# A change to a kernel

A Trainium2 kernel in raw Bass. Each change is traced through the code before it is run; then its result is given, and at the end why.

## The inputs

From the reference program:

~~~python
D_MODEL = 1024
BATCH = 1
SEQ = 512
DEPTH = 1
GRID_W = 64
N_MEM = 256
D_HYENA = 512
HYENA_GROUPS = 8
HYENA_ORDER = 2
SHORT_CONV = 3
FILTER_BANDS = 16
FILTER_EMB = 1 + 2 * FILTER_BANDS
FILTER_FF = 64
DECAY_TARGET = 1e-2
FAST_DECAY_PCT = 0.3
SLOW_DECAY_PCT = 1.5
N_Q_HEADS = 8
N_KV_HEADS = 2
HEAD_DIM = 64
D_ATTN = N_Q_HEADS * HEAD_DIM
D_KV = N_KV_HEADS * HEAD_DIM
Q_BLOCK = 128
ROPE_THETA = 10000.0
D_MIX = D_HYENA + D_ATTN
D_IN = (HYENA_ORDER + 1) * D_HYENA + D_ATTN + 2 * D_KV
MEM_HEADS = 4
MEM_HEAD_DIM = 128
D_MEM_ATTN = MEM_HEADS * MEM_HEAD_DIM
N_GROUPS = 4
EXPERTS_PER_GROUP = 4
N_EXPERTS = N_GROUPS * EXPERTS_PER_GROUP
TOP_K = 2
D_EXPERT = 512
EPS = 1e-6
kernel_name = 'hybrid_hyena_gqa_hmoe_encoder'
~~~

The reference program's inputs, by name, type and shape:

~~~text
x: float32 [1, 512, 1024]
mem: float32 [1, 256, 1024]
norm_mix: float32 [1, 1024]
w_in: float32 [1, 1024, 2304]
hyena_short_w: float32 [1, 3, 1536]
hyena_short_b: float32 [1, 1536]
filt_w1: float32 [1, 33, 64]
filt_b1: float32 [1, 64]
filt_w2: float32 [1, 64, 64]
filt_b2: float32 [1, 64]
filt_w3: float32 [1, 64, 2048]
filt_sin_freq: float32 [1, 2, 64]
hyena_skip: float32 [1, 2, 512]
attn_q_norm: float32 [1, 64]
attn_k_norm: float32 [1, 64]
out_norm_hyena: float32 [1, 512]
out_norm_attn: float32 [1, 512]
w_out: float32 [1, 1024, 1024]
norm_xattn: float32 [1, 1024]
norm_mem: float32 [1, 1024]
w_q_mem: float32 [1, 1024, 512]
w_k_mem: float32 [1, 1024, 512]
w_v_mem: float32 [1, 1024, 512]
mem_q_norm: float32 [1, 128]
mem_k_norm: float32 [1, 128]
w_o_mem: float32 [1, 512, 1024]
norm_moe: float32 [1, 1024]
w_router_grp: float32 [1, 1024, 4]
b_router_grp: float32 [1, 4]
w_router_exp: float32 [1, 1024, 16]
b_router_exp: float32 [1, 16]
w_gate: float32 [1, 16, 1024, 512]
w_up: float32 [1, 16, 1024, 512]
w_down: float32 [1, 16, 512, 1024]
~~~

## The kernel

This version passes the check below. Parts that the changes do not touch are left out, as marked.

~~~python
from contextlib import ExitStack
import numpy as np
import concourse.bass as bass
from concourse import mybir
F32 = mybir.dt.float32
F32R = mybir.dt.float32r
I32 = mybir.dt.int32
ALU = mybir.AluOpType
ACT = mybir.ActivationFunctionType
AX = mybir.AxisListType
P = 128
T, D = 512, 1024
TT, KT = T // P, D // P
NM = 256
MT = NM // P
CH = 512
CT = CH // P
HALF = T // 2
NQ, NKV, HD = 8, 2, 64
MH, MHD = 4, 128
# ... lines 21 to 24 left out
EPS = 1e-6
# ... lines 26 to 37 left out
for _name, _n in (("norm_mix", KT), ("norm_xattn", KT), ("norm_mem", KT), ("norm_moe", KT),
                  ("short_w", 3 * 12), ("short_b", 12), ("skip", 2 * CT), ("hyena_norm", CT),
                  ("attn_norm", CT), ("b1", 1), ("b2", 1), ("freq", 2), ("gmq", 1), ("not_first", 1), ("spare", 1), ("token", TT)):
    COLS[_name] = _at
    _at += _n
NCOLS = _at
ROWS = {}
_at = 0
for _name, _n in (("gq", HD), ("gk", HD), ("gmq", MHD), ("gmk", MHD), ("b_router", NG + NE),
                  ("first4", 4), ("expert", NE), ("extra", 8)):
# ... lines 48 to 59 stand in the diff
    jobs = [("mlp", 0)] + [("memT", j) for j in range(KT // 2)] + [("mlp", 1)]
    def filt(o, tiles):
        return [("filt", o, t, way) for t in tiles for way in range(2)]
    def spec(o, f):
        return [("spec", o, f, c) for c in range(4)]
    jobs += [("hT", 0, k) for k in range(KT)] + [("mk", j) for j in range(MT)] + filt(0, range(4))
# ... lines 66 to 69 left out
    for o in range(2):
        jobs += ([("zT", o, k) for k in range(4)] if o else []) + [("fwd", o, f, c) for f in range(2) for c in range(4)]
        jobs += [("u", c) for c in range(8, 12)] if o == 0 else [(key, i) for key in ("q", "kv") for i in range(TT)]
        jobs += [("inv", o, c) for c in range(CT)]
    jobs += [("kT", 0), ("kT", 1), ("qT", 0), ("qT", 1)]
    n = TT * NQ
    jobs += [("S", s) for s in range(AHEAD)]
    for s in range(-2, n):
        if s >= 0 and s % TT == 1:
            jobs += [("O", s // TT)]
        if s + 2 + AHEAD < n:
            jobs += [("S", s + 2 + AHEAD)]
        if s + 2 < n:
            jobs += [("PT", s + 2)]
        if s in OT_STEPS:
            jobs += [("OT", OT_STEPS.index(s))]
        if s in KT_STEPS:
            jobs += [("kT", 2 + KT_STEPS.index(s))]
        if s in QT_STEPS:
            jobs += [("qT", 2 + QT_STEPS.index(s))]
        if s in HN_STEPS:
            jobs += [("hn", HN_STEPS.index(s))]
        if s in HR_STEPS:
            jobs += [("hr", HR_STEPS.index(s))]
    jobs += [("OT", NQ - 1)]
    jobs += [("yT", k) for k in range(CT)]
# ... lines 96 to 105 left out
    jobs += [("mo", h) for h in range(MH)]
# ... lines 107 to 110 left out
    jobs += [("count",), ("records",), ("gates",)]
    return jobs
def build(nc, a, out, xn_dram, y_dram):
    with ExitStack() as ctx:
        base = nc.sbuf_base + (-nc.sbuf_base) % 64
        used = []
        def at(name, kb, shape, dt=F32):
            return nc.alloc_sbuf_tensor_at(name, shape, dt, offset=base + int(kb * KB))
# ... lines 119 to 160 left out
        q_split = at("q_split", 136, [P, TT, NQ, 2, HD], F32R)
        k_split = at("k_split", 160, [P, TT, NKV, 3, HD], F32R)
        qT = at("qT", 104, [P, NQ, T], F32R)
        kT = at("kT", 88, [P, NKV, 2, T], F32R)
        v_split = at("v_split", 192, [P, TT, NKV, 2, HD], F32R)
        mkT = at("mkT", 168, [P, MH, NM])
        x2 = at("x2", 120, [P, TT, D])
        yT_hi = at("yT_hi", 136, [P, KT, T], F32R)
        yT_lo = at("yT_lo", 64, [P, KT, T], F32R)
        att = at("att", 152, [P, TT, 512])
# ... lines 171 to 174 left out
        inv_wide = at("inv_wide", 176, [P, TT, CT, 2, HD])
# ... lines 176 to 178 left out
        y_sq = at("y_sq", 176, [P, CT, CH])
        xn = at("xn", 136, [P, TT, D])
        mq = at("mq", 152, [P, TT, 512])
        mqT = at("mqT", 160, [P, MH, T])
        mpT = at("mpT", 176, [P, MH, MT, T])
        moT_hi = at("moT_hi", 104, [P, MH, T], F32R)
        moT_lo = at("moT_lo", 112, [P, MH, T], F32R)
# ... lines 186 to 224 left out
        blk = at("blk", 202, [P, P])
        tri = at("tri", 202.5, [P, P])
        small = at("small", 203, [P, 400])
        banks = [ctx.enter_context(nc.psum_tensor(f"bank{b}", [P, 512], F32)) for b in range(8)]
        def sem(name):
            return ctx.enter_context(nc.semaphore(name))
        jobs = psum_jobs()
        number, place, uses = {}, {}, [0] * 8
        turn, first_s = 0, jobs.index(("S", 0))
        tail_s = jobs.index(("yT", 0))
        last_s = max(n for n, j in enumerate(jobs) if j[0] == "PT")
# ... lines 236 to 242 stand in the diff
                number[j] = len(number)
                b = 7
            elif j[0] == "mk":
                number[j] = len(number)
                b = 6 + j[1]
            elif j[:2] == ("hT", 0):
                number[j] = len(number)
                b, turn = j[2] % 6, 0
            elif j[0] == "yT":
                number[j] = len(number)
                b = (6, 7, after[4], after[5])[j[1]]
            elif j[:2] == ("wout", 0):
# ... lines 255 to 257 left out
            else:
                number[j] = len(number)
                span = 6 if first_s <= n <= last_s else 8
# ... lines 261 to 267 left out
        def bank(job):
            return banks[place[job][0]]
        def wait_filled(eng, job):
            eng.wait_ge(filled, number[job] + 1)
        def free(ins, job):
            ins.then_inc(freed[place[job][0]], 1)
        def wait_freed(eng, job):
            eng.wait_ge(freed[place[job][0]], place[job][1] + 1)
# ... lines 276 to 294 left out
        s_z = sem("z_ready")
# ... lines 296 to 299 left out
        s_ms = sem("head_sums_ready")
        s_hrms = sem("head_rms_ready")
# ... lines 302 to 315 left out
        s_ysq = sem("y_square_ready")
# ... lines 317 to 319 left out
        s_att = sem("att_normed")
# ... lines 321 to 340 left out
        dchain, achain, pchain = sem("dve_step"), sem("act_step"), sem("pool_step")
# ... lines 342 to 358 left out
        def count(b, j):
# ... lines 360 to 365 left out
        def row(name):
            lo, hi = ROWS[name]
# ... lines 368 to 405 left out
        splits += [("yT", k) for k in range(CT)] + [("hT", 1, k) for k in range(KT)] + [("mo", h) for h in range(MH)]
# ... lines 407 to 410 left out
        NSEQ = TT * NQ
        def column(s):
            return NQ * (s % TT) + s // TT
        def pair_half(buf, s):
            return buf[:, s // 2 % 2, :, (s % 2) * P:(s % 2 + 1) * P]
        def out_head(h):
            return att[:, :, h * HD:(h + 1) * HD]
# ... lines 418 to 420 left out
        def _(sp_):
# ... lines 422 to 441 left out
            for n, m in ((1, ones), (2, blk), (3, tri)):
# ... lines 443 to 448 left out
            for n in range(NSLOT + 1, len(pieces)):
                load_piece(n)
                if n == last_piece["kv"] + NSLOT:
                    wait_freed(sp_, ("inv", 1, CT - 1))
                    sp_.wait_ge(s_z, 2 * CT)
# ... lines 454 to 460 left out
            wait_freed(sp_, ("mo", MH - 1))
# ... lines 462 to 479 left out
            def expert_load(b, q, c):
                e = sp_.value_load(e_tab[0:1, bass.ds(b, 1)], min_val=0, max_val=NE - 1)
                sp_.wait_ge(s_used, (count(b - 2, 3), count(b - 2, 7), count(b - 1, 11))[c])
# ... lines 483 to 498 left out
        def _(pool):
            steps = [0]
            def link(ins):
                steps[0] += 1
                ins.then_inc(pchain, 1)
                pool.wait_ge(pchain, steps[0])
# ... lines 505 to 513 stand in the diff
                link(pool.tensor_tensor(x3, x3, small[:, 40 + MH * j:44 + MH * j].unsqueeze(2).to_broadcast([P, MH, MHD]), ALU.mult))
                pool.tensor_tensor(x3, x3, row("gmk").unsqueeze(1).to_broadcast([P, MH, MHD]), ALU.mult).then_inc(s_mkn, 1)
            def out_square(h):
                wait_freed(pool, ("OT", h))
                if h >= 2:
                    pool.wait_ge(s_oss, h - 1)
                pool.tensor_tensor(o_sq[:, h % 2], out_head(h), out_head(h), ALU.mult).then_inc(s_osq, 1)
# ... lines 521 to 526 left out
            pool.tensor_copy(inv_wide[:].rearrange("p t c w d -> p (t c w) d"),
                             small[:, 280:312].unsqueeze(2).to_broadcast([P, 8 * TT, HD])).then_inc(s_hwide, 1)
            for h in range(3, NQ):
# ... lines 530 to 541 left out
            def gather(b, q):
                if isinstance(b, int):
                    index = rec_i[:, b:b + 1]
                    if b >= 2:
                        pool.wait_ge(s_t, 2 * b - 2)
                else:
                    index = gather_i[:, q, :]
                    pool.wait_ge(s_t, 2 * b - 2)
                    pool.tensor_copy(index, rec_i[:, bass.ds(b, 1)]).then_inc(s_gi, 1)
                    pool.wait_ge(s_gi, b - 3)
                    pool.sem_inc(waited_pool, 1)
                pool.indirect_dma_start(hg[q][:], None, xn_dram, bass.IndirectOffsetOnAxis(ap=index, axis=0),
# ... lines 554 to 588 left out
        def _(act):
            steps = [0]
            def link(ins):
                steps[0] += 1
                ins.then_inc(achain, 1)
                act.wait_ge(achain, steps[0])
# ... lines 595 to 598 left out
            eps = small[:, 395:396]
            def rms(src, first, n, count):
                for i in range(n):
                    act.activation(fb_flat, src[:, i, :], ACT.Square, accum_out=small[:, first + i:first + i + 1])\
                        .then_inc(s_sq, 1)
                    act.wait_ge(s_sq, count - n + i + 1)
                act.activation(small[:, 16 + first:16 + first + n], small[:, first:first + n], ACT.Sqrt,
                               bias=eps, scale=1.0 / D).then_inc(s_rms, 1)
            act.wait_ge(ld["cols"], 16)
            link(act.activation(eps, col("token"), ACT.Copy, scale=0.0, bias=EPS))
# ... lines 609 to 624 left out
            def head_rms(first, n, width, count, floor=None):
                act.wait_ge(s_ms, count)
                act.activation(small[:, first:first + n], small[:, first:first + n], ACT.Sqrt, bias=eps if floor is None else floor,
                               scale=1.0 / width).then_inc(s_hrms, 1)
            def weight_hi(lo, n):
                for m in range(lo, lo + n):
                    act.wait_ge(ring_ld[ring(m)], 16 * ring_turn(m))
                    if reuses(m):
                        wait_used(act, m - NSLOT)
                    act.activation(w_hi[ring(m)][:], w_raw[ring(m)][:], ACT.Copy).then_inc(s_wh, 1)
            def split_hi(job, dst, scale=1.0):
                wait_filled(act, job)
                act.activation(dst, bank(job)[:], ACT.Copy, scale=scale).then_inc(s_hi, 1)
            def centre_tap(lo):
                for c in range(lo, lo + 4):
                    job = ("u", c)
                    wait_filled(act, job)
                    act.activation(u[:, c, :].rearrange("p (two m) -> p two m", two=2),
                                   bank(job)[:].rearrange("p (m two) -> p two m", two=2), ACT.Identity,
                                   bias=col("short_b", c), scale=col("short_w", 12 + c)).then_inc(s_conv, 1)
            def evac(key, n, dst, scale=None):
                for j in range(n):
# ... lines 647 to 649 left out
                    free(act.activation(out_, bank((key, j))[:, 0:out_.shape[1]], ACT.Copy, scale=by), (key, j))
# ... lines 651 to 662 left out
            for j in range(KT // 2):
                job = ("memT", j)
                wait_filled(act, job)
                for c in range(2):
                    k = 2 * j + c
                    ins = act.activation(memT_hi[:, k, :], bank(job)[:, c * NM:(c + 1) * NM], ACT.Copy, scale=col("norm_mem", k))
                ins.then_inc(s_hi, 1)
            sine(0, a1)
            weight_hi(0, 3)
# ... lines 672 to 677 left out
            weight_hi(3, 1)
# ... lines 679 to 685 left out
            weight_hi(4, 3)
            abs_pair(0, 0)
            abs_pair(0, 1)
            weight_hi(7, 1)
# ... lines 690 to 692 left out
            weight_hi(8, 3)
# ... lines 694 to 698 left out
            weight_hi(11, 1)
            abs_pair(1, 3)
            weight_hi(12, 2)
            centre_tap(0)
            evac_odd(("spec", 1, 0))
            weight_hi(14, 1)
# ... lines 705 to 707 left out
            weight_hi(15, 2)
            act.wait_ge(ld["rows"], 16)
            act.activation(row("gq"), row("gq"), ACT.Copy, scale=HD ** -0.5).then_inc(s_gq, 1)
            weight_hi(17, 1)
            centre_tap(4)
            weight_hi(18, 1)
            evac_odd(("fwd", 0, 0))
            evac_odd(("fwd", 0, 1))
            weight_hi(19, 3)
            centre_tap(8)
            weight_hi(22, 1)
# ... lines 719 to 721 left out
            head_rms(40, MT * MH, MHD, 1)
            weight_hi(23, 3)
            for i in range(TT):
# ... lines 725 to 728 left out
                act.activation(q_sq[:, i, :], bank(job)[:], ACT.Square).then_inc(s_qsq, 1)
                free(act.activation(qkv[:, i, 0:512], bank(job)[:], ACT.Copy), job)
# ... lines 731 to 742 left out
            head_rms(230, TT * NKV, HD, 2)
# ... lines 744 to 746 left out
                ins = act.activation(k_split[:, :, :, w, :], qkv[:, :, 512:640].rearrange("p i (g d) -> p i g d", d=HD), ACT.Copy)
            ins.then_inc(s_khi, 1)
            q_split_hi(3, 5)
            def kT_evac(j):
                wait_filled(act, ("kT", j))
                free(act.activation(kT[:, j // 2, j % 2, :], bank(("kT", j))[:], ACT.Copy), ("kT", j))
# ... lines 753 to 758 stand in the diff
                act.activation(small[:, 280:312], small[:, 280:312], ACT.Sqrt, bias=eps, scale=1.0 / HD).then_inc(s_hroot, 1)
            kT_evac(0)
            kT_evac(1)
            qT_evac(0)
            head_rms(240, TT * NQ, HD, 3)
            act.activation(small[:, 398:399], eps, ACT.Exp)
            qT_evac(1)
            def gqa_exp(s):
                act.wait_ge(s_max, s + 1)
                if s >= NPR:
                    wait_filled(act, ("PT", s - NPR))
                c0 = column(s)
                free(act.activation(pr[:, s % NPR, :], bank(("S", s))[:], ACT.Exp, bias=small[:, 100 + c0:101 + c0],
                                    scale=small[:, 240 + c0:241 + c0],
                                    accum_out=small[:, 140 + c0:141 + c0]), ("S", s))
            def gqa_pt_hi(s):
                wait_filled(act, ("PT", s))
                if s >= NPR:
                    act.wait_ge(s_asq, s // 2 - 1)
                act.activation(pair_half(pT_hi, s), bank(("PT", s))[:].rearrange("p (k n) -> p k n", k=4), ACT.Copy).then_inc(s_phi, 1)
            def out_copy(h):
                act.wait_ge(s_asq, 2 * h + 2)
                if h >= 2:
                    wait_filled(act, ("OT", h - 2))
                free(act.activation(oT[:, h % 2, :], bank(("O", h))[:], ACT.Copy), ("O", h))
            def out_rows(h):
# ... lines 785 to 790 stand in the diff
                gqa_pt_hi(s)
                if s + AHEAD < NSEQ:
                    gqa_exp(s + AHEAD)
                if s % TT == 0 and s > 0:
                    out_copy(s // TT - 1)
                if s - 1 in OT_STEPS:
                    out_rows(OT_STEPS.index(s - 1))
                if s - 1 in KT_STEPS:
# ... lines 799 to 812 stand in the diff
            def tile_norm(first, jobkey, count, i):
                wait_freed(act, (jobkey, 0, i))
                wait_freed(act, (jobkey, 1, i))
                act.activation(fb_flat, x2[:, i, :], ACT.Square, accum_out=small[:, first + i:first + i + 1])\
                    .then_inc(s_sq, 1)
                act.wait_ge(s_sq, count + i + 1)
                act.activation(small[:, 16 + first + i:17 + first + i], small[:, first + i:first + i + 1], ACT.Sqrt,
                               bias=eps, scale=1.0 / D).then_inc(s_rms, 1)
            weight_hi(35, 2)
            for j in range(2):
                wait_filled(act, ("mkT", j))
                free(act.activation(mkT[:, 2 * j:2 * j + 2, :].rearrange("p h m -> p (h m)"), bank(("mkT", j))[:], ACT.Copy),
# ... lines 825 to 829 left out
            weight_hi(37, 2)
            act.wait_ge(s_xn, TT + 2)
            evac("mq", TT, lambda i: mq[:, i, :], 24)
            def mqT_evac(i):
                job = ("mqT", i)
                wait_filled(act, job)
                free(act.activation(mqT[:, :, i * P:(i + 1) * P], bank(job)[:].rearrange("p (h n) -> p h n", h=MH), ACT.Copy,
# ... lines 837 to 843 stand in the diff
            def mem_exp(s):
                i, hp = s // 2, s % 2
                act.wait_ge(s_max, NSEQ + s + 1)
                if s >= NPR:
                    wait_filled(act, ("MPT", s - NPR))
                for c in range(2):
                    ins = act.activation(pr[:, s % NPR, c * NM:(c + 1) * NM], bank(("MS", s))[:, c * NM:(c + 1) * NM], ACT.Exp,
                                         bias=small[:, 180 + 2 * s + c:181 + 2 * s + c],
                                         scale=small[:, 40 + MH * i + 2 * hp + c:41 + MH * i + 2 * hp + c],
                                         accum_out=small[:, 200 + 2 * s + c:201 + 2 * s + c])
                free(ins, ("MS", s))
            def mem_pt(s):
# ... lines 856 to 858 left out
                free(act.activation(mpT[:, 2 * hp:2 * hp + 2, :, i * P:(i + 1) * P],
# ... lines 860 to 866 left out
            weight_hi(39, 3)
            for h in range(MH):
# ... lines 869 to 888 left out
            def hi_part(b, slot_, part, j):
                if not isinstance(b, int) or count(b, j) > NHI:
                    act.wait_ge(s_used, count(b, j) - NHI)
                act.activation(e_hi[buffer(b, j)][:], slot[slot_][:, 1024 * part:1024 * (part + 1)], ACT.Copy).then_inc(s_ehi, 1)
            def hi_parts(b, q, lo, hi):
                for j in range(lo, hi):
                    kind, part = j // 4, j % 4
                    slot_ = 3 * q + kind if kind < 2 else 3 * (1 - q) + 2
                    act.wait_ge(w_ld[slot_], (b - q) * 8 + 16 if kind < 2 else (b + q) * 8)
                    hi_part(b, slot_, part, j)
# ... lines 899 to 907 left out
            def silu(b):
                act.wait_ge(s_used, count(b, 3))
# ... lines 910 to 915 left out
            def out_evac(b, q, used):
                act.wait_ge(s_used, used)
                act.wait_ge(s_meta, b + 1)
                act.activation(eo[q][:, 0:512], banks[5][:], ACT.Copy, scale=meta_g[:, q, :])
                act.activation(eo[q][:, 512:D], banks[6][:], ACT.Copy, scale=meta_g[:, q, :]).then_inc(s_oa, 1)
            def turn(b, q):
# ... lines 922 to 925 left out
                if not isinstance(b, int) or b >= 2:
                    out_evac(b - 2, q, count(b - 1, 11))
# ... lines 928 to 969 left out
        def _(dve):
            steps = [0]
            def link(ins):
                steps[0] += 1
                ins.then_inc(dchain, 1)
                dve.wait_ge(dchain, steps[0])
            def range_reduce(j):
# ... lines 977 to 984 left out
                hi = 6.28125
# ... lines 986 to 990 left out
            def weight_lo(lo, n):
                for m in range(lo, lo + n):
                    dve.wait_ge(s_wh, m + 1)
                    slot_ = ring(m)
                    dve.tensor_tensor(w_lo[slot_][:], w_raw[slot_][:], w_hi[slot_][:].bitcast(F32), ALU.subtract)\
                        .then_inc(s_wl, 1)
            def split_lo(job, dst, hi, scale):
                dve.wait_ge(s_hi, splits.index(job) + 1)
# ... lines 999 to 1002 left out
            for j in range(KT // 2):
                job = ("memT", j)
                dve.wait_ge(s_hi, splits.index(job) + 1)
# ... lines 1006 to 1017 left out
            dve.reciprocal(small[:, 16:18], small[:, 16:18]).then_inc(s_xn, 1)
# ... lines 1019 to 1119 left out
            ins.then_inc(s_ms, 1)
# ... lines 1121 to 1123 left out
            def pointwise(o, f, weights=()):
                if o == 1 and f == 0:
                    wait_filled(dve, ("inv", 0, CT - 1))
# ... lines 1127 to 1157 left out
            def gated(o, c):
                n = CT * o + c
                wait_freed(dve, ("inv", o, c))
                dve.scalar_tensor_tensor(u[:, c, :], u[:, c, :], small[:, 60 + n:61 + n], u[:, CT * (o + 1) + c, :],
                                         ALU.mult, ALU.mult).then_inc(s_z, 1)
            def qk(i):
                return qkv[:, i, 0:640].rearrange("p (h d) -> p h d", d=HD)
            def roped(i, keys_done):
                x3 = qk(i)[:, 0:NQ, :]
                t3 = rope_tmp[:, 0:NQ * HD].rearrange("p (h d) -> p h d", d=HD)
                link(dve.tensor_tensor(x3, x3, row("gq").unsqueeze(1).to_broadcast([P, NQ, HD]), ALU.mult))
                x5 = qkv[:, i, 0:NQ * HD].rearrange("p (h s w d) -> p h s w d", s=2, w=2, d=HD // 4)
                t5 = rope_tmp[:, 0:NQ * HD].rearrange("p (h s w d) -> p h s w d", s=2, w=2, d=HD // 4)
                sn = rope[:, 1, i, :].rearrange("p (s w d) -> p s w d", s=2, w=2)
                for w in range(2):
                    for s in range(2):
                        ins = dve.tensor_tensor(t5[:, :, s, w, :], x5[:, :, s, 1 - w, :],
                                                sn[:, s, w, :].unsqueeze(1).to_broadcast([P, NQ, HD // 4]), ALU.mult)
                link(ins)
                link(dve.tensor_tensor(x3, x3, rope[:, 0, i, :].unsqueeze(1).to_broadcast([P, NQ, HD]), ALU.mult))
# ... lines 1178 to 1180 left out
            weight_lo(19, 1)
            pointwise(0, 1)
            weight_lo(20, 2)
            outer_taps(8)
            for c in range(CT):
# ... lines 1186 to 1188 left out
            weight_lo(22, 1)
            pointwise(1, 0)
            weight_lo(23, 1)
# ... lines 1192 to 1195 left out
            weight_lo(25, 1)
            dve.wait_ge(s_ms, 1)
            def keys_roped():
                x4 = qkv[:, :, NQ * HD:(NQ + NKV) * HD].rearrange("p i (h d) -> p i h d", d=HD)
                x6 = qkv[:, :, NQ * HD:(NQ + NKV) * HD].rearrange("p i (h s w d) -> p i h s w d", s=2, w=2, d=HD // 4)
# ... lines 1201 to 1205 left out
                link(dve.tensor_tensor(x4, x4, inv.unsqueeze(3).to_broadcast([P, TT, NKV, HD]), ALU.mult))
                link(dve.tensor_tensor(x4, x4, row("gk").unsqueeze(1).unsqueeze(1).to_broadcast([P, TT, NKV, HD]), ALU.mult))
                for w in range(2):
                    for s in range(2):
                        ins = dve.tensor_tensor(t6[:, :, :, s, w, :], x6[:, :, :, s, 1 - w, :],
                                                sn[:, :, s, w, :].unsqueeze(2).to_broadcast([P, TT, NKV, HD // 4]), ALU.mult)
                link(ins)
                link(dve.tensor_tensor(x4, x4, cs.unsqueeze(2).to_broadcast([P, TT, NKV, HD]), ALU.mult))
# ... lines 1214 to 1221 left out
            keys = qkv[:, :, NQ * HD:(NQ + NKV) * HD].rearrange("p i (h d) -> p i h d", d=HD)
            sq = rope_tmp[:, 0:512].rearrange("p (i h d) -> p i h d", i=TT, d=HD)
            link(dve.tensor_tensor(sq, keys, keys, ALU.mult))
            dve.tensor_reduce(small[:, 230:238], rope_tmp[:, 0:512].rearrange("p (h d) -> p h d", d=HD), AX.X, ALU.add)\
                .then_inc(s_ms, 1)
            dve.wait_ge(s_ms, 2)
# ... lines 1228 to 1234 left out
            dve.wait_ge(s_hrms, 2)
            link(dve.reciprocal(small[:, 230:238], small[:, 230:238]))
# ... lines 1237 to 1244 left out
            dve.tensor_reduce(small[:, 240:272], q_sq[:].rearrange("p i (h d) -> p (i h) d", d=HD), AX.X, ALU.add).then_inc(s_ms, 1)
            for c in range(CT):
                skipped(1, c)
            dve.wait_ge(s_hrms, 3)
            dve.reciprocal(small[:, 240:272], small[:, 240:272]).then_inc(s_qinv, 1)
            def hyena_inverse():
                dve.wait_ge(s_hroot, 1)
                dve.reciprocal(small[:, 280:312], small[:, 280:312]).then_inc(s_hrec, 1)
            def hyena_norm(c):
                job = ("hr", c)
                wait_filled(dve, job)
                free(dve.scalar_tensor_tensor(u[:, c, :], u[:, c, :], col("hyena_norm", c), bank(job)[:], ALU.mult, ALU.mult), job)
                wait_freed(dve, job)
                in_time = u[:, c, :].rearrange("p (two m) -> p m two", two=2)
                def pairs(ap):
                    return ap.rearrange("p (m two) -> p m two", two=2)
                link(dve.tensor_copy(pairs(yT_hi[:, c, :]), in_time))
                dve.tensor_tensor(pairs(yT_lo[:, c, :]), in_time, pairs(yT_hi[:, c, :].bitcast(F32)), ALU.subtract)\
                    .then_inc(s_yh, 1)
# ... lines 1264 to 1270 stand in the diff
                top = small[:, 100 + c0:101 + c0]
                link(dve.tensor_reduce(top, bank(("S", s))[:], AX.X, ALU.max, negate=True))
                dve.tensor_tensor(top, top, small[:, 240 + c0:241 + c0], ALU.mult).then_inc(s_max, 1)
            def gqa_lo(s):
                job = ("PT", s)
                dve.wait_ge(s_phi, s + 1)
                free(dve.tensor_tensor(pair_half(pT_lo, s), bank(job)[:].rearrange("p (k n) -> p k n", k=4),
                                       pair_half(pT_hi, s).bitcast(F32), ALU.subtract), job)
# ... lines 1279 to 1284 stand in the diff
            dve.wait_ge(s_hrms, 1)
            dve.reciprocal(small[:, 40:48], small[:, 40:48]).then_inc(s_minv, 1)
            dve.wait_ge(s_vhi, 1)
            dve.tensor_tensor(v_split[:, :, :, 1, :], qkv[:, :, 640:768].rearrange("p i (g d) -> p i g d", d=HD),
                              v_split[:, :, :, 0, :].bitcast(F32), ALU.subtract).then_inc(s_vlo, 1)
            for s in range(NSEQ):
                if s + AHEAD + 1 < NSEQ:
                    gqa_max(s + AHEAD + 1)
                gqa_lo(s)
                if GATED_STEP <= s < GATED_STEP + CT:
# ... lines 1295 to 1322 stand in the diff
                    wait_filled(dve, job)
                    xs = x2[:, i, h * 512:(h + 1) * 512]
                    free(dve.tensor_tensor(xs, xs, bank(job)[:], ALU.add), job)
            dve.wait_ge(ld["x2"], 16 * TT)
            for k in range(CT):
                split_lo(("yT", k), yT_lo[:, CT + k, :], yT_hi[:, CT + k, :], col("attn_norm", k))
            weight_lo(29, 3)
            residual("wout", 0)
            weight_lo(32, 4)
            residual("wout", 1)
            weight_lo(36, 1)
# ... lines 1334 to 1336 left out
            dve.reciprocal(small[:, 24:28], small[:, 24:28]).then_inc(s_xn, 1)
            weight_lo(37, 2)
            for i in range(TT):
                wait_freed(dve, ("mq", i))
                ins = head_sums(mq[:, i, :].rearrange("p (h d) -> p h d", d=MHD),
                                att_sq[:].rearrange("p (h d) -> p h d", d=MHD), small[:, 40 + MH * i:44 + MH * i])
# ... lines 1343 to 1349 stand in the diff
            def mem_max(s):
                wait_filled(dve, ("MS", s))
                c0 = 40 + MH * (s // 2) + 2 * (s % 2)
                top = small[:, 180 + 2 * s:182 + 2 * s]
                link(dve.tensor_reduce(top, bank(("MS", s))[:].rearrange("p (h m) -> p h m", h=2), AX.X, ALU.max, negate=True))
                dve.tensor_tensor(top, top, small[:, c0:c0 + 2], ALU.mult).then_inc(s_max, 1)
            def mem_probs(s):
# ... lines 1357 to 1359 left out
                link(dve.reciprocal(small[:, 224:226], small[:, 200 + 2 * s:202 + 2 * s]))
# ... lines 1361 to 1370 left out
            weight_lo(39, 3)
            for h in range(MH):
                split_lo(("mo", h), moT_lo[:, h, :], moT_hi[:, h, :], 1.0)
            def R(lo, n):
                return rt[:, lo:lo + n]
            def R3(lo, w, n=TT):
                return rt[:, lo:lo + n * w].rearrange("p (t w) -> p t w", w=w)
            def bc(x, w):
                return x.unsqueeze(2).to_broadcast([P, TT, w])
            def tile_residual(i, h):
# ... lines 1381 to 1383 left out
                free(dve.tensor_tensor(xs, xs, bank(job)[:], ALU.add), job)
            def x2T_lo(i, halves=range(2)):
                for h in halves:
                    job = ("x2T", i, h)
                    dve.wait_ge(s_hi, splits.index(job) + 1)
                    at_ = (slice(None), slice(4 * h, 4 * h + 4), slice(i * P, (i + 1) * P))
                    free(dve.tensor_tensor(hT_lo[at_], bank(job)[:].rearrange("p (k n) -> p k n", k=4), hT_hi[at_].bitcast(F32),
                                           ALU.subtract), job)
            def tile_xn(i):
                dve.wait_ge(s_rms, 2 + TT + i + 1)
                link(dve.reciprocal(small[:, 28 + i:29 + i], small[:, 28 + i:29 + i]))
# ... lines 1395 to 1397 left out
            def tile_logits(i):
# ... lines 1399 to 1402 left out
                free(dve.scalar_tensor_tensor(lg[:, i, :], bank(job)[:, 0:20], r, part_, ALU.mult, ALU.add), job)
# ... lines 1404 to 1406 left out
            link(dve.tensor_tensor(scaled, wr[:], cols[:, c0:c0 + KT].unsqueeze(2).to_broadcast([P, KT, NG + NE]), ALU.mult))
# ... lines 1408 to 1412 left out
            dve.tensor_tensor(less[:], iota[:, 0:NE].unsqueeze(1).to_broadcast([P, NE, NE]),
                              iota[:, 0:NE].unsqueeze(2).to_broadcast([P, NE, NE]), ALU.is_lt)
# ... lines 1415 to 1449 left out
            first4 = row("first4").unsqueeze(1).to_broadcast([P, TT, 4])
            def first_only(dst, x, top, scratch, scratch1):
                link(dve.tensor_tensor(dst, x, bc(top, 4), ALU.is_equal))
# ... lines 1453 to 1475 left out
            for t in range(TT):
                dve.tensor_tensor(E12[:, t], ohg[:, t, :].unsqueeze(2).to_broadcast([P, NG, EPG]),
                                  both4[:, t, :].unsqueeze(1).to_broadcast([P, NG, EPG]), ALU.mult).then_inc(s_oh, 1)
# ... lines 1479 to 1508 left out
            hi, xsel, places, blocks = R(780, 8), R(800, 8), R(820, 8), R(840, 8)
# ... lines 1510 to 1566 left out
            def lo_part(b, slot_, part, j):
                dve.wait_ge(s_ehi, count(b, j))
# ... lines 1569 to 1586 left out
            def act_mul(b):
                dve.wait_ge(s_silu, b + 1)
                dve.wait_ge(s_used, count(b, 7))
# ... lines 1590 to 1592 left out
            def actT_lo(b, hi=gaT_hi, dst=gaT_lo):
                dve.wait_ge(s_ahi, b + 1)
                dve.tensor_tensor(dst[:], banks[4][:], hi[:].bitcast(F32), ALU.subtract).then_inc(s_alo, 1)
# ... lines 1596 to 1634 left out
        def _(pe):
# ... lines 1636 to 1670 left out
            def chunk_jobs(name, act_hi, act_lo, weights_first=False, width=512, part=slice(None), split=None, filler=None):
                for n in range(first_piece[name], last_piece[name] + 1)[part]:
                    _, k0, nk, _, jobs_ = pieces[n]
                    if filler and n == filler[0]:
                        constant_products(filler[1], filler[2])
                    pe.wait_ge(s_wl, n + 1)
                    wh, wl = piece_view(w_hi, n), piece_view(w_lo, n)
                    for j, job in enumerate(jobs_):
                        if k0 == 0:
                            open_bank(pe, job)
                        tile_ = slice(j * P, (j + 1) * P)
                        for kk in range(nk):
                            k = k0 + kk
                            if split and j == 0:
                                wait_freed(pe, split(k))
                            final = n == last_piece[name] and kk == nk - 1
                            for m, (act_, w_) in enumerate(((act_hi, wh), (act_hi, wl), (act_lo, wh))):
                                if weights_first:
                                    left, right = w_[:, kk, tile_], act_[:, k, :]
                                else:
                                    left, right = act_[:, k, tile_], w_[:, kk, :]
                                ins = pe.matmul(bank(job)[:, 0:width], left, right, start=(k == 0 and m == 0),
                                                stop=(final and m == 2))
                            if final:
                                done(ins)
                    if not final:
                        ins.then_inc(ring_used, 1)
# ... lines 1698 to 1703 left out
            def l1_job(o):
# ... lines 1705 to 1709 left out
                for c in range(CT):
# ... lines 1711 to 1723 left out
            def z_jobs(o):
                for k in range(4):
                    if k == 0:
                        if o == 0:
                            for c in range(CT):
                                wait_freed(pe, ("u", c))
                        else:
                            constant_products(("zT", 1, 0), 7)
                            pe.wait_ge(s_z, CT)
                    transposes(("zT", o, k), [u[:, c, k * P:(k + 1) * P] for c in range(CT)])
# ... lines 1734 to 1739 left out
            chunk_jobs("mk", memT_hi, memT_lo, part=slice(0, 3), split=lambda k: ("memT", k // 2))
            hT_jobs(0, x_in, lambda k: pe.wait_ge(s_xn, TT))
            chunk_jobs("mk", memT_hi, memT_lo, part=slice(3, 4), split=lambda k: ("memT", k // 2))
# ... lines 1743 to 1745 left out
            chunk_jobs("mv", memT_hi, memT_lo)
# ... lines 1747 to 1753 left out
            chunk_jobs("v", hT_hi, hT_lo, weights_first=True)
# ... lines 1755 to 1758 left out
            chunk_jobs("g1", hT_hi, hT_lo, weights_first=True)
            l1_job(1)
            def fwd_jobs(o):
                for f in range(2):
                    for c in range(4):
# ... lines 1764 to 1773 left out
                        for k in range(2):
                            hi, lo = (d[:, k, c, f * P:(f + 1) * P] for d in (dft_hi, dft_lo))
                            z_h, z_l = zt_hi[:, 2 * par + k, :], zt_lo[:, 2 * par + k, :]
                            pairs += [(hi, z_h), (lo, z_h), (hi, z_l)]
                        done(accumulate(job, bank(job)[:], pairs))
            def inv_jobs(o):
# ... lines 1780 to 1784 left out
                for c in range(CT):
# ... lines 1786 to 1793 left out
            chunk_jobs("g2", hT_hi, hT_lo, weights_first=True)
# ... lines 1795 to 1797 left out
            chunk_jobs("q", hT_hi, hT_lo)
            chunk_jobs("kv", hT_hi, hT_lo, width=256)
# ... lines 1800 to 1806 left out
            kT_job(0)
            kT_job(1)
            pe.wait_ge(s_qlo, TT)
            for h in range(2):
                qT_job(h)
            def hyena_sums(n):
# ... lines 1813 to 1820 stand in the diff
                    pe.wait_ge(s_hwide, 1)
                transposes(("hr", c), [inv_wide[:, t, c].rearrange("p w d -> p (w d)") for t in range(TT)])
            def score(s):
                i, h = s % TT, s // TT
                job = ("S", s)
                open_bank(pe, job)
                if i == 0:
                    wait_freed(pe, ("qT", h))
                if s in (0, NSEQ // 2):
                    for part in range(2):
                        wait_freed(pe, ("kT", 2 * (h // 4) + part))
                done(accumulate(job, bank(job)[:], [(qT[:, h, i * P:(i + 1) * P], kT[:, h // 4, part, :]) for part in range(2)]))
            def pt(s):
                if s < len(FILL):
                    constant_products(("PT", s), FILL[s])
                wait_freed(pe, ("S", s))
                transposes(("PT", s), [pr[:, s % NPR, k * P:(k + 1) * P] for k in range(4)])
            def pv(j):
# ... lines 1839 to 1844 left out
                for s in (2 * j, 2 * j + 1):
                    wait_freed(pe, ("PT", s))
# ... lines 1847 to 1852 left out
            def out_T(h):
                job = ("OT", h)
# ... lines 1855 to 1861 left out
            def output_tile(n, j):
                _, k0, nk, _, jobs_ = pieces[n]
                pe.wait_ge(s_wl, n + 1)
                pe.wait_ge(s_yh, k0 + nk)
                wh, wl = piece_view(w_hi, n), piece_view(w_lo, n)
                job = jobs_[j]
                if k0 == 0:
                    open_bank(pe, job)
                tile_ = slice(j * P, (j + 1) * P)
                for kk in range(nk):
                    k = k0 + kk
                    pe.matmul(bank(job)[:], yT_hi[:, k, tile_], wh[:, kk, :], start=(k == 0), stop=False)
                    pe.matmul(bank(job)[:], yT_hi[:, k, tile_], wl[:, kk, :], start=False, stop=False)
                    ins = pe.matmul(bank(job)[:], yT_lo[:, k, tile_], wh[:, kk, :], start=False, stop=False)
                if j == TT - 1:
                    ins.then_inc(ring_used, 1)
            wo0 = first_piece["wo0"]
            for s in range(AHEAD):
                score(s)
            for s in range(-2, NSEQ):
                if s + 2 + AHEAD < NSEQ:
                    score(s + 2 + AHEAD)
                if s + 2 < NSEQ:
                    pt(s + 2)
                if s in OT_STEPS:
                    out_T(OT_STEPS.index(s))
                if s in KT_STEPS:
                    kT_job(2 + KT_STEPS.index(s))
                if s in QT_STEPS:
                    qT_job(2 + QT_STEPS.index(s))
                if s in HN_STEPS:
                    hyena_sums(HN_STEPS.index(s))
                if s in HR_STEPS:
                    hyena_inverse_T(HR_STEPS.index(s))
                for m in range(2 * (s - NSEQ) + 6, 2 * (s - NSEQ) + 8):
                    if m >= 0:
# ... lines 1898 to 1910 stand in the diff
                transposes(("mkT", j), [mk[:, m, h * MHD:(h + 1) * MHD] for h in (2 * j, 2 * j + 1) for m in range(MT)])
            hT_jobs(1, x2, residual_done("wout"))
            chunk_jobs("wq", hT_hi, hT_lo, split=lambda k: ("hT", 1, k))
            for i in range(TT):
                wait_freed(pe, ("mq", i))
                transposes(("mqT", i), [mq[:, i, h * MHD:(h + 1) * MHD] for h in range(MH)])
# ... lines 1917 to 1940 left out
            for h in range(MH):
                job = ("mo", h)
                open_bank(pe, job)
                done(accumulate(job, bank(job)[:], [(mv[:, k, h * MHD:(h + 1) * MHD], mpT[:, h, k, :]) for k in range(MT)]))
            def wom_tile(i, h):
# ... lines 1946 to 1948 left out
                for n in (n0, n0 + 1):
                    pe.wait_ge(s_wl, n + 1)
                    wh, wl = piece_view(w_hi, n), piece_view(w_lo, n)
                    for kk in range(2):
# ... lines 1953 to 1955 left out
                        tile_ = slice(i * P, (i + 1) * P)
                        pe.matmul(bank(job)[:], moT_hi[:, k, tile_], wh[:, kk, :], start=(k == 0), stop=False)
                        pe.matmul(bank(job)[:], moT_hi[:, k, tile_], wl[:, kk, :], start=False, stop=False)
                        ins = pe.matmul(bank(job)[:], moT_lo[:, k, tile_], wh[:, kk, :], start=False, stop=(k == MH - 1))
# ... lines 1960 to 1964 left out
            def router_half(i, h):
# ... lines 1966 to 1968 left out
                tile_ = slice(i * P, (i + 1) * P)
# ... lines 1970 to 1977 left out
            def keep_clock(dst, n):
                for _ in range(n):
                    pe.matmul(dst, ones_r[:], ones_r[:].unsqueeze(1).to_broadcast([P, 4, P]), start=True, stop=True)
# ... lines 1981 to 1998 left out
            job = ("count",)
# ... lines 2000 to 2036 left out
            def gate_up(b, q):
# ... lines 2038 to 2047 left out
                for j in range(8):
# ... lines 2049 to 2052 left out
                    kind, part = j // 4, j % 4
                    pe.wait_ge(s_elo, count(b, j))
# ... lines 2055 to 2070 left out
            def down(b, q, turn_, parts=range(4)):
# ... lines 2072 to 2074 left out
                for k in parts:
                    pe.wait_ge(s_elo, count(turn_, 8 + k))
# ... lines 2077 to 2104 left out
            for half in range(2):
                for k in range(4):
                    pe.wait_ge(s_elo, count(nb, k))
# ... lines 2108 to 2196 left out
~~~

## The check

Each version is built for the chip and then run in the instruction-level simulator with its race detector on. The run must end, and the outputs must be finite and agree with the reference within bounds. A version can fail by a data race, a semaphore race, a deadlock, NaN or inf, wrong values, a read of memory that it has not written, or a refusal by the build. The simulator fills memory that was never written with NaN and refuses most reads of bytes that still belong to an earlier tile. The race detector takes semaphore waits and drains, with what follows from them, as order. Queue order serves between TensorE's matmuls and transposes, except in the row-tile case below; on another engine it does not order a compute instruction's write after an earlier compute instruction's read, whatever the distance. It also counts as data races, when nothing orders them, two engines on one PSUM bank and 32-partition quadrant, reads included; two matmuls from different row tiles of one tiling mode into one bank and quadrant; and two Pool instructions in which different Q7 cores both read or both write the same 16 partitions, the cores being counted from each operand's start partition. A wait on an engine's compute instruction covers its earlier compute instructions. Most reads of SBUF or PSUM bytes last written under another tensor's name are refused, padding included.

## Change 1, to the kernel above

~~~diff
--- before.py
+++ after.py
@@ -48,12 +48,14 @@
     ROWS[_name] = (_at, _at + _n)
     _at += _n
 NROWS = _at
-HR_STEPS = [20, 21, 23, 24]
+HR_STEPS = [16, 20, 24, 28]
 GATED_STEP = 1
-HN_STEPS = [7, 11, 12, 15]
+HN_STEPS = [8, 12]
 MK_STEP = 9
-QT_STEPS = [1, 3, 9, 13, 17, 19]
-KT_STEPS = [5, 8]
+QT_STEPS = [1, 5, 9, 13, 17, 21]
+KT_STEPS = [3, 7]
+EARLY = NQ - 2
+EARLY_STEP = TT * EARLY + 5
 OT_STEPS = [TT * h + 6 for h in range(NQ - 1)]
 FILL = [3, 3, 2, 2] + [1] * 6
 def psum_jobs():
@@ -236,7 +238,7 @@
         for n, j in enumerate(jobs):
             if j[0] == "O":
                 b = 6
-            elif first_s < n < tail_s and j[0] not in ("S", "PT"):
+            elif first_s < n < tail_s and j[0] in ("OT", "hn", "hr"):
                 number[j] = len(number)
                 b = 7
             elif j[0] == "gates":
@@ -505,9 +507,6 @@
             pool.memset(a2[FF:P, 0:1], 0.0).then_inc(s_w3, 1)
             pool.wait_ge(s_qinv, 1)
             pool.tensor_tensor(ident_pair[:], ident[:, 0:HD], ident[:, HD:P], ALU.add).then_inc(s_pair, 1)
-            for c in range(CT):
-                pool.wait_ge(s_z, CT + c + 1)
-                pool.tensor_tensor(y_sq[:, c, :], u[:, c, :], u[:, c, :], ALU.mult).then_inc(s_ysq, 1)
             def mk_normed(j):
                 pool.wait_ge(s_minv, 1)
                 x3 = mk[:, j, :].rearrange("p (h d) -> p h d", d=MHD)
@@ -753,6 +752,9 @@
             def qT_evac(h):
                 wait_filled(act, ("qT", h))
                 free(act.activation(qT[:, h, :], bank(("qT", h))[:], ACT.Copy), ("qT", h))
+            def y_square(c):
+                act.wait_ge(s_z, CT + c + 1)
+                act.activation(y_sq[:, c, :], u[:, c, :], ACT.Square).then_inc(s_ysq, 1)
             def hyena_root():
                 for n in range(len(HN_STEPS)):
                     wait_freed(act, ("hn", n))
@@ -785,6 +787,10 @@
                 job = ("OT", h)
                 wait_filled(act, job)
                 free(act.activation(out_head(h), bank(job)[:, 0:TT * HD].rearrange("p (i d) -> p i d", i=TT), ACT.Copy), job)
+            def out_root(lo, hi, count):
+                top = small[:, 340:340 + TT * NQ].rearrange("p (i h) -> p i h", h=NQ)[:, :, lo:hi]
+                act.wait_ge(s_ms, count)
+                act.activation(top, top, ACT.Sqrt, scale=1.0 / HD).then_inc(s_hrms, 1)
             for s in range(AHEAD):
                 gqa_exp(s)
             for s in range(NSEQ):
@@ -799,14 +805,18 @@
                     kT_evac(2 + KT_STEPS.index(s - 1))
                 if s - 1 in QT_STEPS:
                     qT_evac(2 + QT_STEPS.index(s - 1))
-                if s == HN_STEPS[-1] + 2:
+                if GATED_STEP < s <= GATED_STEP + CT:
+                    y_square(s - GATED_STEP - 1)
+                if s == HN_STEPS[-1] + 1:
                     hyena_root()
-                if s in (11, 14, 17):
-                    weight_hi(26 + (s - 11) // 3, 1)
-            act.activation(small[:, 398:399], eps, ACT.Sqrt)
+                if s in (8, 10, 19):
+                    weight_hi(26 + (8, 10, 19).index(s), 1)
+                if s == EARLY_STEP:
+                    act.activation(small[:, 398:399], eps, ACT.Sqrt)
+                    out_root(0, EARLY, 4)
             out_copy(NQ - 1)
             out_rows(NQ - 1)
-            head_rms(340, TT * NQ, HD, 4, floor=0.0)
+            out_root(EARLY, NQ, 5)
             for k in range(CT):
                 split_hi(("yT", k), yT_hi[:, CT + k, :], col("attn_norm", k))
             weight_hi(29, 6)
@@ -837,7 +847,7 @@
                                     scale=col("gmq")), job)
             for i in range(TT - 1):
                 mqT_evac(i)
-            head_rms(40, TT * MH, MHD, 5)
+            head_rms(40, TT * MH, MHD, 6)
             act.activation(small[:, 398:399], eps, ACT.Exp)
             mqT_evac(TT - 1)
             act.wait_ge(s_mqn, 1)
@@ -1264,7 +1274,7 @@
             def hyena_sums(n):
                 job = ("hn", n)
                 wait_filled(dve, job)
-                free(dve.tensor_copy(small[:, 280 + 8 * n:288 + 8 * n], bank(job)[:, 0:8]), job)
+                free(dve.tensor_copy(small[:, 280 + 16 * n:296 + 16 * n], bank(job)[:, 0:16]), job)
             def gqa_max(s):
                 wait_filled(dve, ("S", s))
                 c0 = column(s)
@@ -1279,6 +1289,22 @@
             def out_sums(h):
                 dve.wait_ge(s_osq, h + 1)
                 return dve.tensor_reduce(small[:, 340:372].rearrange("p (i h) -> p i h", h=NQ)[:, :, h], o_sq[:, h % 2], AX.X, ALU.add)
+            def heads(base, lo, hi):
+                return small[:, base:base + TT * NQ].rearrange("p (i h) -> p i h", h=NQ)[:, :, lo:hi]
+            def out_roots(lo, hi):
+                bottom, top = heads(140, lo, hi), heads(340, lo, hi)
+                for k in range(TT * lo, TT * hi):
+                    wait_freed(dve, ("S", k))
+                link(dve.tensor_tensor(bottom, bottom, bottom, ALU.mult))
+                dve.scalar_tensor_tensor(top, bottom, EPS * HD, top, ALU.mult, ALU.add).then_inc(s_ms, 1)
+            def out_normed(lo, hi, roots):
+                top = heads(340, lo, hi)
+                dve.wait_ge(s_hrms, roots)
+                link(dve.reciprocal(top, top))
+                for h in range(lo, hi, 2):
+                    o4 = att[:, :, h * HD:(h + 2) * HD].rearrange("p i (h d) -> p i h d", d=HD)
+                    dve.tensor_tensor(o4, o4, heads(340, h, h + 2).unsqueeze(3).to_broadcast([P, TT, 2, HD]), ALU.mult)\
+                        .then_inc(s_att, 1)
             dve.wait_ge(s_qinv, 1)
             for s in range(AHEAD + 1):
                 gqa_max(s)
@@ -1295,28 +1321,23 @@
                     gated(1, s - GATED_STEP)
                 if s - 1 in HN_STEPS:
                     hyena_sums(HN_STEPS.index(s - 1))
-                if s == HN_STEPS[-1] + 3:
+                if s == HN_STEPS[-1] + 1:
                     hyena_inverse()
-                if s in (12, 15, 19):
-                    weight_lo(26 + (12, 15, 19).index(s), 1)
+                if s in (10, 12, 22):
+                    weight_lo(26 + (10, 12, 22).index(s), 1)
                 if s - 3 in OT_STEPS:
                     out_sums(OT_STEPS.index(s - 3)).then_inc(s_oss, 1)
-                if s - 2 in HR_STEPS:
-                    hyena_norm(HR_STEPS.index(s - 2))
-            for k in range(NSEQ):
-                wait_freed(dve, ("S", k))
-            link(dve.tensor_tensor(small[:, 140:172], small[:, 140:172], small[:, 140:172], ALU.mult))
+                if s - 1 in HR_STEPS:
+                    hyena_norm(HR_STEPS.index(s - 1))
+                if s == EARLY_STEP:
+                    out_roots(0, EARLY)
+                if s == EARLY_STEP + 1:
+                    out_normed(0, EARLY, 4)
             for h in (NQ - 2, NQ - 1):
                 ins = out_sums(h)
             link(ins)
-            dve.scalar_tensor_tensor(small[:, 340:372], small[:, 140:172], EPS * HD, small[:, 340:372], ALU.mult, ALU.add)\
-                .then_inc(s_ms, 1)
-            dve.wait_ge(s_hrms, 4)
-            link(dve.reciprocal(small[:, 340:372], small[:, 340:372]))
-            for i in range(TT):
-                o3 = att[:, i, :].rearrange("p (h d) -> p h d", d=HD)
-                dve.tensor_tensor(o3, o3, small[:, 340 + NQ * i:340 + NQ * (i + 1)].unsqueeze(2).to_broadcast([P, NQ, HD]),
-                                  ALU.mult).then_inc(s_att, 1)
+            out_roots(EARLY, NQ)
+            out_normed(EARLY, NQ, 5)
             def residual(jobkey, h):
                 for i in range(TT):
                     job = (jobkey, h, i)
@@ -1343,7 +1364,7 @@
                 if i < TT - 1:
                     link(ins)
             ins.then_inc(s_ms, 1)
-            dve.wait_ge(s_hrms, 5)
+            dve.wait_ge(s_hrms, 6)
             link(dve.reciprocal(small[:, 40:56], small[:, 40:56]))
             link(dve.tensor_scalar(small[:, 40:56], small[:, 40:56], MHD ** -0.5, None, ALU.mult))
             dve.tensor_copy(small[0:1, 397:398], small[0:1, 40:41]).then_inc(s_mqn, 1)
@@ -1813,8 +1834,9 @@
                 job = ("hn", n)
                 open_bank(pe, job)
                 pe.wait_ge(s_ysq, CT)
-                for c in range(CT):
-                    ins = pe.matmul(bank(job)[:, 2 * c:2 * c + 2], y_sq[:, c, n * P:(n + 1) * P], blk[:, 0::HD], start=True, stop=True)
+                for m in range(2 * CT):
+                    t, c = divmod(2 * CT * n + m, CT)
+                    ins = pe.matmul(bank(job)[:, 2 * m:2 * m + 2], y_sq[:, c, t * P:(t + 1) * P], blk[:, 0::HD], start=True, stop=True)
                 done(ins)
             def hyena_inverse_T(c):
                 if c == 0:
@@ -1898,13 +1920,17 @@
                         output_tile(wo0 + m // TT, m % TT)
                 if s >= 0 and s % 2 == 1:
                     pv(s // 2)
-            for j in range(2, TT):
-                output_tile(wo0 + 1, j)
+            output_tile(wo0 + 1, 2)
             out_T(NQ - 1)
-            pe.wait_ge(s_att, TT)
-            for k in range(CT):
+            output_tile(wo0 + 1, 3)
+            def yT_job(k):
+                pe.wait_ge(s_att, k + 1)
                 transposes(("yT", k), [att[:, i, k * P:(k + 1) * P] for i in range(TT)])
-            chunk_jobs("wo0", yT_hi, yT_lo, part=slice(2, None), split=lambda k: ("yT", k - CT))
+            for k in range(CT - 1):
+                yT_job(k)
+            chunk_jobs("wo0", yT_hi, yT_lo, part=slice(2, 3), split=lambda k: ("yT", k - CT))
+            yT_job(CT - 1)
+            chunk_jobs("wo0", yT_hi, yT_lo, part=slice(3, 4), split=lambda k: ("yT", k - CT))
             chunk_jobs("wo1", yT_hi, yT_lo)
             pe.wait_ge(s_mkn, MT)
             for j in range(2):
~~~

### Trace

1. Diff in order.
 - Step lists move: `HR_STEPS` to 16/20/24/28, `HN_STEPS` to 8/12, `QT_STEPS` to 1/5/9/13/17/21, `KT_STEPS` to 3/7. `EARLY` = 6 and `EARLY_STEP` = 29 are new.
 - Bank map: only OT, hn and hr take bank 7, so the loop's kT and qT jobs join the six rotating banks.
 - `y_sq` squares move from Pool to ACT (`s_ysq`), at ACT steps 2 to 5.
 - `out_root` on ACT uses small 340:372, `s_ms`, `s_hrms`.
 - ACT's hyena root, weight pieces 26 to 28 and the mem `head_rms` count change.
 - DVE: `hyena_sums` copies 16 columns; `out_roots`/`out_normed` are split into heads 0..5 and 6..7 (small 140, 340, `att`, `s_att`); `hyena_norm` runs at `s - 1 in HR_STEPS`; the mem wait becomes 6.
 - PE: `hn` does 8 matmuls per job; yT jobs wait per k; the `wo0` chunks split around `yT_job(3)`.

2. hn layout. Job n writes columns 2m, 2m+1 with `t, c = divmod(8n+m, 4)`. Job 0 covers t = 0,1 and job 1 covers t = 2,3. Destination 280+16n+2m equals 280+(4t+c)*2, which is the `t c w` order that `inv_wide` expects. The range 280:312 is filled exactly.

3. Is `y_square` ordered? DVE increments `s_z` in `gated(1, c)` at steps 1..4. ACT waits for `CT + c + 1` at steps 2..5. Those DVE instructions follow `s_qinv` on DVE, so the removed Pool wait is covered. PE's `pe.wait_ge(s_ysq, CT)` gets 4 increments before hn at step 8. `inv_wide` shares offset 176 with `y_sq`. Its contents come from `s_hrec`, after both hn banks are freed and so after PE's reads. The Pool line waiting for that is left out.

4. Does the removed Pool wait expose `out_square(0)`? It waits for OT 0 freed, which ACT does at step 7, after ACT's own `s_z` >= 8 wait at step 5. That chain replaces the old one.

5. Could hyena root and inverse deadlock at step 13? ACT runs `gqa_pt_hi(13)` first, then waits for hn 1 freed. DVE runs `gqa_lo(13)`, `hyena_sums(1)`, then waits for `s_hroot`. PE issued hn 1 at step 12, with bank 7 last used by OT 1 (step 10, freed at ACT step 11). No cycle exists.

6. Rotating banks with the extras. PE step 4 opens after kT 2 (step 3) and qT 2 (step 1): S(6+A) reuses qT 2's bank, freed at ACT step 2. PT(6) reuses S(4+A)'s, freed by exp at ACT step 4, which needs PT(4) from PE step 2. At step 13, qT 5 needs an earlier PT bank, at latest PT(13), released by `gqa_lo(13)`, which precedes `hyena_inverse` in DVE order. These close without a cycle.

7. Counts. `s_ms` and `s_hrms` reach 3 before the loop, then 4 (heads 0..5), 5 (heads 6..7), 6 (mem). `s_att` gets 3 early increments and 1 late, and `yT_job(k)` waits for k+1; block k holds heads 2k and 2k+1, so the match is right.

8. `out_roots(0, 6)` at step 29. `out_sums(5)` runs at 26+3 = 29, earlier in the same iteration, and writes small 340. The `link` on `bottom` comes after it, and a wait on that instruction covers `out_sums(5)`, so the `scalar_tensor_tensor` reads settled data. `wait_freed` over S 0..23 covers the denominators. ACT's later accumulators use heads 6 and 7, other columns. `att` heads 0..5 were read by Pool before `s_osq` reached 6. ACT's out_rows(6) writes head 6 only.

9. The moved `hyena_norm` writes `yT_hi[:, c, :]`. Whose bytes are those? `yT_hi` is at 136 KB, shape [P, 8, 512] in 4-byte elements: 2 KB per c. `q_split` is also at 136 KB, shape [P, 4, 8, 2, 64]: 4 KB per token tile, 512 bytes per head. So c = 0 covers 136..138, tile 0 heads 0..3, and c = 1 covers 138..140, tile 0 heads 4..7. The body of `qT_job` is left out, but the buffer's shape, the `s_qlo` wait and `ident_pair` for hi+lo fit qT h transposing head h of every tile out of `q_split`.

10. c = 0: hr 0 is at PE step 16 and DVE writes at step 17. Heads 0..3 were read by PE at latest at step 5 (qT 3). DVE's wait for hr 0 filled covers those PE instructions, so this write is ordered.

11. c = 1: hr 1 is at PE step 20. DVE runs `hyena_norm(1)` at step 21. `QT_STEPS.index(21)` = 5, so qT 7 is issued at PE step 21 and reads `q_split[:, 0, 7]`, bytes 139.5..140 KB. DVE's `link(dve.tensor_copy(pairs(yT_hi[:, c, :]), in_time))` writes the same bytes.

12. Does another DVE wait cover qT 7? `gqa_max(22 + AHEAD)` waits for a score issued at PE step 20. `gqa_lo(21)` waits for `s_phi` 22, hence PT 21 from PE step 19. `wait_filled` on hr 1 reaches PE step 20. `wait_freed(dve, job)` is DVE's own increment. Through ACT, `qT_evac(7)` comes at ACT step 22, after `s_phi` 22. In the reverse direction, PE at step 21 waits only for older banks and exps, not for hr 1 freed; bank 7 is next opened by OT 4 at step 22. The read and write are unordered. In the old lists the last qT was at 19 and the first hr at 20, so waiting for hr 0 covered every `q_split` read; the new lists lose that.

13. Later writes: c = 2 at DVE step 25 and c = 3 at 29 wait for hr at PE steps 24 and 28, past qT 7. Only c = 1 is exposed.

14. Ranking. Counts, layouts and split normalisation hold. The unordered pair in steps 11 and 12 exists on every schedule. PE usually runs ahead, so the values may come out right, but the detector should report `yT_hi` against `q_split`. The forecast is a data race.

Verdict before the run: it fails with a data race (chance of passing: 5 in 100).

### Result

The version failed with a data race.

~~~text
RaceCondition: Single-core race (core 0)
WRITE(yT_hi_108) without proper synchronization with prior op READ(q_split_101) which is PE instruction #1244, but this WRITE is only synchronized with PE instructions through #1237.
Prior Instruction I-5247 :  PE Matmult wait:S[bank1_freed]>=24 out=[dt.float32@bank1_set:[[512, 128], [1, 128]]] in=[dt.float32@ident_180_set:[[128, 128], [1, 128]], dt.float32@q_split_101_set+896:[[4096, 128], [1, 128]]] start_tensor_calc=True stop_tensor_calc=True is_transpose=True tile_size=(128, 128) tile_position=(0, 0) 
Current Instruction I-2778 : DVE TensorCopy wait:S[bank7_freed]>=20 out=[dt.float32r@yT_hi_108_set+512:[[4096, 128], [1, 512]]] in=[dt.float32@u_79_set+512:[[6144, 128], [1, 256], [256, 2]]]  update:S[dve_step]++1
~~~

## Trying a fix

Steps 9 to 12 found this. DVE's `TensorCopy` to `yT_hi_108` at element 512 is `hyena_norm(1)`; PE #1244 reads `q_split_101` at +896, head 7 of tile 0, in qT 7. Ordering reaches only #1237. The write needs qT 7's completion; waiting there leaves every step list and bank turn alone.

~~~diff
--- before.py
+++ after.py
@@ -1266,4 +1266,6 @@
                 free(dve.scalar_tensor_tensor(u[:, c, :], u[:, c, :], col("hyena_norm", c), bank(job)[:], ALU.mult, ALU.mult), job)
                 wait_freed(dve, job)
+                if c == 1:
+                    wait_filled(dve, ("qT", NQ - 1))
                 in_time = u[:, c, :].rearrange("p (two m) -> p m two", two=2)
                 def pairs(ap):
~~~

The `filled` wait covers qT 7's last transpose, so both `yT` writes of `hyena_norm(1)` follow every read of `q_split`; c = 2 and 3 come later still. The new risk is a deadlock: PE step 21 needs exps and `gqa_lo` results that precede this point in DVE order, and bank 7 is already released, so no cycle appears. A second race, in `yT_lo` or in a left-out buffer, could have been hidden; that is the larger doubt. Chance of passing: 82 in 100.

The patched version passed the check.

The run confirms that one `filled` wait, on qT 7, clears the race and that no deadlock or second fault follows; the patched version was not run on a chip. This cures the fault: the copy now follows the last `q_split` read. It gives up overlap of `hyena_norm(1)`'s `yT` writes with qT 7. Placing hr 1 at step 21 would be another mend, untested. That `filled` marks the end of qT 7 rests on the left-out `qT_job`.

## Why change 1 failed

The check states the rule: a write needs order by semaphore waits or drains, or by what follows from them, after an earlier read on another engine, here of the same bytes under two names.

The Trainium skill's "Trainium Architecture — The Big Picture" calls unsynced concurrent access a real hazard. Here a late PE would transpose overwritten queries.

The trace in hindsight. The forecast was right. Steps 9, 11 and 12 decided it. The message also confirms that qT 7 transposes head 7 out of `q_split`, as step 9 inferred from the unprinted `qT_job`. Step 9 is wrong to cite `ident_pair` as part of that job: the message shows a transpose through the full 128x128 `ident`, which leaves hi and lo in separate partitions. The bytes read are the same.

Step 6 has a false phrase: qT 5 "needs an earlier PT bank, at latest PT(13)". Six rotating jobs back are PT(15), S(15+A), PT(14), S(14+A), PT(13), S(13+A), so the bank is that of S(13+A), freed by `gqa_exp(13 + AHEAD)` before `hyena_root()`. No cycle follows. Both counts assume plain rotation, whose lines are left out.

Step 3 left the Pool wait on `s_hrec` unseen; the patched version still has that code, and its pass settles the point.

To carry over. When step lists are reshuffled, check each buffer that overlays another: the order that guards each overwrite must still cover the last read of the old bytes that it replaces, here the last qT that reads those bytes against the write after each hr.
